# A change to a kernel

A Trainium2 kernel in Tile. Each change is traced through the code before it is run; then its result is given, and at the end why.

## The inputs

From the reference program:

~~~python
D_MODEL = 1024
BATCH = 1
SEQ = 512
DEPTH = 1
HEAD_DIM = 64
BLOCK = 128
EPS = 1e-6
NEG_INF = -1e30
SWA_Q_HEADS = 8
SWA_KV_HEADS = 2
SWA_WINDOW = 128
DIL_PATTERNS = ((128, 1), (512, 4), (2048, 16))
N_DIL = 3
DIL_HEADS = 4
SSM_GROUP = 16
SSM_GROUPS = 32
SSM_WIDTH = SSM_GROUP * SSM_GROUPS
SSM_STATE = 64
DT_MIN = 1e-3
DT_MAX = 1e-1
N_BRANCH = 3
FFN_DIM = 2816
CONV_WIDTH = 3
A_Q = SWA_Q_HEADS * HEAD_DIM
A_KV = SWA_KV_HEADS * HEAD_DIM
B_Q = N_DIL * DIL_HEADS * HEAD_DIM
B_KV = DIL_HEADS * HEAD_DIM
GATE_W = N_BRANCH * D_MODEL
IN_SPLITS = (A_Q, A_KV, A_KV, B_Q, B_KV, B_KV, SSM_WIDTH, GATE_W)
IN_WIDTH = A_Q + 2 * A_KV + B_Q + 2 * B_KV + SSM_WIDTH + GATE_W
kernel_name = "hybrid_swa_dilated_s5_gated_block"
~~~

## The kernel

This version passes the check below. Parts that the changes do not touch are left out, as marked.

~~~python
import math
from contextlib import ExitStack
import concourse.bass as bass
import concourse.tile as tile
from concourse import mybir
from concourse._compat import with_exitstack
from concourse.masks import make_identity
F32 = mybir.dt.float32
F32R = mybir.dt.float32r
I32 = mybir.dt.int32
AF = mybir.ActivationFunctionType
ALU = mybir.AluOpType
AX = mybir.AxisListType
NWARM = 32
AUX_FIRST = (20, 33, 35)
T = 512
DM = 1024
KD = DM // 128
NT = T // 128
FF = 2816
NF = FF // 128
EPS = 1e-6
NEG = -1e30
SCALE = 0.125
C_QA, C_KA, C_VA, C_QD, C_KD, C_VD, C_U, C_G = 0, 512, 640, 768, 1536, 1792, 2048, 2560
# ... lines 26 to 32 left out
):
    nc = tc.nc
    V, S, G, PE, SY = nc.vector, nc.scalar, nc.gpsimd, nc.tensor, nc.sync
    ctx.enter_context(tc.manual_schedule())
    const = ctx.enter_context(tc.tile_pool(name="const", bufs=1))
    st = ctx.enter_context(tc.tile_pool(name="st", bufs=4))
    hp_ = ctx.enter_context(tc.tile_pool(name="hT", bufs=1))
    yp = ctx.enter_context(tc.tile_pool(name="y8k", bufs=3))
    sl = ctx.enter_context(tc.tile_pool(name="sl", bufs=46))
    dr = ctx.enter_context(tc.tile_pool(name="dr", bufs=2, space=bass.MemoryType.DRAM))
    psp = ctx.enter_context(tc.tile_pool(name="psp", bufs=2, space=bass.MemoryType.PSUM))
    PSB = {"mm": 2, "sc": 2, "pt": 2, "o": 2}
    def slot(shape, dt=F32, name="s"):
        return sl.tile(shape, dt, tag="s", name=name)
    def y8(shape, dt=F32, name="y"):
        return yp.tile(shape, dt, tag="y8", name=name)
    def bank(tag, shape=(128, 512), name=None):
        return psp.tile(list(shape), F32, tag=tag, bufs=PSB[tag], name=name or tag)
    def cst(shape, name, dt=F32):
        return const.tile(shape, dt, name=name)
    def copy_act(o, i, scale=None):
        if scale is None:
            S.activation(o, i, AF.Copy)
        else:
            S.activation(o, i, AF.Copy, scale=scale)
    class Chunk:
        def __init__(self, loads, pieces):
            self.loads, self.defs, self.p = loads, pieces, {}
            self.own = pieces[0][2] is not None
        def load(self):
            self.raw = st.tile([128, 2048], F32, tag="raw", bufs=2, name="raw")
            for dst, src in self.loads:
                SY.dma_start(dst(self.raw), src)
        def split(self, i, hi_eng=None, lo_eng=None):
            shape, pairs, mk = self.defs[i]
            hi, lo = (mk or piece)(shape, "whi"), (mk or piece)(shape, "wlo")
            for view, src in pairs:
                r = src(self.raw)
                if hi_eng is None:
                    copy_act(view(hi), r)
                else:
                    hi_eng.tensor_copy(view(hi), r)
                (lo_eng or V).tensor_tensor(view(lo), r, view(hi).bitcast(F32), op=ALU.subtract)
            self.p[i] = (hi, lo)
    def piece(shape, tag):
        return st.tile(shape, F32R, tag=tag, name=tag)
    def full(t):
        return t
    def cols(w, c0, nl=1):
        def v(r):
            return r[:, :].rearrange("p (k n) -> p k n", n=256)
        wv = w.rearrange("(k p) n -> p k n", p=128)
        n = KD // nl
        c = Chunk([(lambda r, i=i: v(r)[:, i * n:i * n + n, :], wv[:, i * n:i * n + n, c0:c0 + 256])
                   for i in range(nl)],
                  [([128, 4, 256], [(lambda t: t[:, :, :], lambda r, i=i: v(r)[:, 4 * i:4 * i + 4, :])], None)
                   for i in range(2)])
        c.get = lambda k, a: tuple(t[:, k % 4, a * 128:a * 128 + 128] for t in c.p[k // 4])
        return c
    def qcols(w, cc):
        def v(r):
            return r[:, :].rearrange("p (k g n) -> p k g n", g=2, n=128)
        def src(r, i, j):
            return v(r)[:, 4 * i:4 * i + 4].rearrange("p k g (j d) -> p k j g d", j=2)[:, :, j, :, :]
# ... lines 97 to 106 left out
    def rows(nk, n, loads):
        pc = 1024 // nk
        def v(r):
            return r[:, :].rearrange("p (k n) -> p k n", n=n)
        c = Chunk([(lambda r, d=d: d(v(r)), s) for d, s in loads],
                  [([128, nk, pc], [(lambda t: t[:, :, :], lambda r, i=i: v(r)[:, :, i * pc:(i + 1) * pc])], None)
                   for i in range(n // pc)])
        def get(k, a):
            o = a * 128 % pc
            return tuple(t[:, k, o:o + 128] for t in c.p[a * 128 // pc])
        c.get = get
        return c
    def krows(w, k0, nk, c0, mk=None):
        def v(r):
            return r[:, 0:nk * 512].rearrange("p (k n) -> p k n", n=512)
        c = Chunk([(v, w.rearrange("(k p) n -> p k n", p=128)[:, k0:k0 + nk, c0:c0 + 512])],
                  [([128, 2, 512], [(lambda t: t[:, :, :], lambda r, i=i: v(r)[:, 2 * i:2 * i + 2, :])], None)
                   for i in range(nk // 2)] if mk is None else
                  [([128, 1, 512], [(lambda t: t[:, :, :], lambda r, i=i: v(r)[:, i:i + 1, :])], mk)
                   for i in range(nk)])
        n = 2 if mk is None else 1
        c.get = lambda k: tuple(t[:, k % n, :] for t in c.p[k // n])
        return c
    def mm3(ps, w, xh, xl, first, last):
        wh, wl = w
        PE.matmul(ps, wh, xh, start=first, stop=False)
        PE.matmul(ps, wh, xl, start=False, stop=False)
        PE.matmul(ps, wl, xh, start=False, stop=last)
    def mm3m(ps, xh, xl, w, first, last):
        wh, wl = w
        PE.matmul(ps, xh, wh, start=first, stop=False)
        PE.matmul(ps, xh, wl, start=False, stop=False)
        PE.matmul(ps, xl, wh, start=False, stop=last)
    def tile_mm(ps, w, c, nk, act, o=slice(0, T)):
        for k in range(nk):
            xh, xl = act(k)
            mm3(ps[:, o], w.get(k, c), xh[:, o], xl[:, o], k == 0, k == nk - 1)
# ... lines 144 to 147 left out
    def add(chunk, fn):
        units.append((chunk, fn))
        return len(units) - 1
    def before(u, *fns):
        plan.setdefault(u, []).extend(fns)
    def run(first, live):
        order, start, last = [], [], {}
        for u, (c, _) in enumerate(units):
            if id(c) not in last:
                order.append(c)
                start.append(u)
            last[id(c)] = u
        state = {"loaded": 1, "live": live}
        done = [0] * len(order)
        done[0] = len(first.defs)
        def load_to(n):
            while state["loaded"] < min(n, len(order)):
                order[state["loaded"]].load()
                state["loaded"] += 1
# ... lines 167 to 204 left out
    def emit(fn):
        if deferring[0]:
            queue.append(fn)
        else:
            fn()
    def pump(n):
        for _ in range(min(n, len(queue))):
            queue.pop(0)()
    def ts(o, i, s1, op0, s2=None, op1=None):
        if op1 is None:
            emit(lambda: V.tensor_scalar(o, i, s1, None, op0=op0))
        else:
            emit(lambda: V.tensor_scalar(o, i, s1, s2, op0=op0, op1=op1))
        return o
    def stt(o, a, s, b, op0, op1):
        emit(lambda: V.scalar_tensor_tensor(o, a, s, b, op0=op0, op1=op1))
        return o
    def tt(o, a, b, op, eng=None):
        emit(lambda: (eng or V).tensor_tensor(o, a, b, op=op))
        return o
    mhalf, epsv = cst([128, 1], "mhalf"), cst([128, 1], "epsv")
    V.memset(mhalf, -0.5)
    V.memset(epsv, EPS)
    warm = cst([128, 1], "warm")
    S.activation(warm, mhalf, AF.Tanh)
# ... lines 230 to 232 left out
    def load_x(t):
        SY.dma_start(xa[t // 2][:, t % 2, :], x[0, t * 128:(t + 1) * 128, :])
# ... lines 235 to 261 left out
    sink = cst([128, 8], "sink")
    SY.dma_start(sink, attn_sinks.to_broadcast([128, 8]))
    hT = [hp_.tile([128, KD, T], F32R, tag=n, name=n) for n in ("hTh", "hTl")]
    stat = cst([128, 32], "stat")
    def rstd_of(dst, ss):
        V.tensor_scalar(dst, ss, 1.0 / DM, EPS, op0=ALU.mult, op1=ALU.add)
        G.tensor_tensor(dst, dst, mhalf.to_broadcast(list(dst.shape)), op=ALU.pow)
    def to_hT(pair, xs, gcol, dst, tags, hook=lambda: None):
        for kk in range(KD // 2):
# ... lines 271 to 276 left out
            for k in (2 * kk, 2 * kk + 1):
                S.activation(dst[0][:, k, o], pb[:, k % 2, :], AF.Copy, scale=gcol[:, k:k + 1])
            for k in (2 * kk, 2 * kk + 1):
                V.scalar_tensor_tensor(dst[1][:, k, o], pb[:, k % 2, :], gcol[:, k:k + 1],
# ... lines 281 to 285 left out
    def square1(t):
        junk = st.tile([128, DM], F32, tag="whi", name="junk")
        S.activation(junk, xa[t // 2][:, t % 2, :], AF.Square, accum_out=stat[:, t:t + 1])
    def rstd1(t):
        rstd_of(stat[:, 4 + t:5 + t], stat[:, t:t + 1])
    def scale1(t):
        xv, rs = xa[t // 2][:, t % 2, :], stat[:, 4 + t:5 + t]
        if t % 2 == 0:
            V.tensor_scalar(xv, xv, rs, None, op0=ALU.mult)
        else:
            copy_act(xv[:, 512:], xv[:, 512:], scale=rs)
            V.tensor_scalar(xv[:, :512], xv[:, :512], rs, None, op0=ALU.mult)
    def trans1(pair, hook=lambda: None):
        to_hT(pair, [lambda k, i=i: xa[pair][:, i, k * 128:(k + 1) * 128] for i in range(2)], vcol[:, 0:8], hT,
              ("pt", "sc", "pt", "sc"), hook)
    def h_act(k):
        return hT[0][:, k, :], hT[1][:, k, :]
# ... lines 303 to 305 left out
    def u_first(c):
        for a in range(2):
            ups[c, a] = bank("mm" if c == 0 else "o")
        half = KD // 2
        for kind, ks in ((0, range(KD)), (2, range(half)), (1, range(KD)), (2, range(half, KD))):
            for a in range(2):
                for k in ks:
                    w, xa_ = cu[c].get(k, a)[kind // 2], h_act(k)[kind % 2]
                    PE.matmul(ups[c, a][:, P0_], w, xa_[:, P0_], start=kind == 0 and k == 0,
                              stop=kind == 2 and k == KD - 1)
    def u_second(c):
        if c == 0:
            uT[0] = y8([128, 4, T], name="uT")
        for a in range(2):
            tile_mm(ups[c, a], cu[c], a, KD, h_act, P1_)
            copy_act(uT[0][:, 2 * c + a, :], ups[c, a])
# ... lines 322 to 327 left out
    def masks_pool():
        G.memset(maskA, 0.0)
        G.memset(maskB, 0.0)
        for m_, strict in ((maskA, 1), (maskB, 0)):
            G.affine_select(out=m_[:, 128:256], in_=m_[:, 128:256], pattern=[[-1, 128]], base=0,
                            channel_multiplier=1, compare_op=ALU.is_ge, fill=NEG)
            G.affine_select(out=m_[:, 0:128], in_=m_[:, 0:128], pattern=[[1, 128]], base=-strict,
                            channel_multiplier=-1, compare_op=ALU.is_ge, fill=NEG)
    def masks_dve():
        V.tensor_reduce(mod4, ident[:, :].rearrange("p (a b) -> p b a", b=4), axis=AX.X, op=ALU.add)
        V.tensor_scalar(mod4, mod4, -1.0, -NEG, op0=ALU.add, op1=ALU.mult)
        V.tensor_tensor(mask2[:, :].rearrange("p (a b) -> p a b", b=4),
                        maskB[:, 128:256].rearrange("p (a b) -> p a b", b=4),
                        mod4[:, None, :].to_broadcast([128, 32, 4]), op=ALU.min)
        V.tensor_scalar(nsink, sink, -1.0, None, op0=ALU.mult)
        V.tensor_reduce(i32, ident[:, :].rearrange("p (b c) -> p c b", c=32), axis=AX.X, op=ALU.add)
    cnt = [0]
    def tiny(n=16, dt=F32):
        cnt[0] += 1
        return cst([128, n], f"t{cnt[0]}", dt)[:, :]
    MUL, ADD, SUB = ALU.mult, ALU.add, ALU.subtract
    MAGIC = 12582912.0
    ex = [tiny() for _ in range(4)]
    exi = tiny(dt=I32)
    def exact_exp(o, i):
        c, k, r, p = ex
        ts(c, i, -87.0, ALU.max, 88.0, ALU.min)
        ts(k, c, 1.0 / math.log(2.0), MUL, MAGIC, ADD)
        ts(k, k, MAGIC, SUB)
        stt(r, k, -0.693359375, c, MUL, ADD)
        stt(r, k, 2.12194440e-4, r, MUL, ADD)
        ts(p, r, 1.0 / 5040.0, MUL)
        for f in (720.0, 120.0, 24.0, 6.0, 2.0, 1.0):
            stt(p, p, 1.0 / f, r, ADD, MUL)
        ts(exi, k, 127.0, ADD, 8388608.0, MUL)
        return stt(o, p, 1.0, exi.bitcast(F32), ADD, MUL)
    def exact_sincos(sn, cs, th):
        k, r, r2, s = ex
        ts(k, th, 2.0 / math.pi, MUL, MAGIC, ADD)
        ts(k, k, MAGIC, SUB)
        stt(r, k, -1.5703125, th, MUL, ADD)
        stt(r, k, -4.837512969970703125e-4, r, MUL, ADD)
        stt(r, k, -7.549789948768648e-8, r, MUL, ADD)
        tt(r2, r, r, MUL)
        ts(s, r2, -1.9515295891e-4, MUL)
        stt(s, s, 8.3321608736e-3, r2, ADD, MUL)
        stt(s, s, -1.6666654611e-1, r2, ADD, MUL)
        stt(s, s, 1.0, r, ADD, MUL)
        c = ts(tiny(), r2, 2.443315711809948e-5, MUL)
        stt(c, c, -1.388731625493765e-3, r2, ADD, MUL)
        stt(c, c, 4.166664568298827e-2, r2, ADD, MUL)
        stt(c, c, -0.5, r2, ADD, MUL)
        ts(c, c, 1.0, ADD)
        f = ts(tiny(), k, 0.25, MUL, -0.375, ADD)
        ts(f, f, MAGIC, ADD)
        ts(f, f, MAGIC, SUB)
        q = stt(tiny(), f, -4.0, k, MUL, ADD)
        e1, e2, e3 = (ts(tiny(), q, float(v), ALU.is_equal) for v in (1, 2, 3))
        odd = tt(tiny(), e1, e3, ADD)
        even = ts(tiny(), odd, -1.0, MUL, 1.0, ADD)
        sg = tt(tiny(), e2, e3, ADD)
        ts(sg, sg, -2.0, MUL, 1.0, ADD)
        cg = tt(tiny(), e1, e2, ADD)
        ts(cg, cg, -2.0, MUL, 1.0, ADD)
        a, b = tt(tiny(), s, even, MUL), tt(tiny(), c, odd, MUL)
        tt(a, a, b, ADD)
        tt(sn, a, sg, MUL)
        a, b = tt(tiny(), c, even, MUL), tt(tiny(), s, odd, MUL)
        tt(a, a, b, ADD)
        tt(cs, a, cg, MUL)
    def cmul(o, a, b, t, eng=None):
        tt(t[0], a[0], b[0], MUL, eng)
        tt(t[1], a[1], b[1], MUL, eng)
        tt(t[2], a[0], b[1], MUL, eng)
        tt(t[3], a[1], b[0], MUL, eng)
        tt(o[0], t[0], t[1], SUB, eng)
        tt(o[1], t[2], t[3], ADD, eng)
    pcol = cst([128, 48], "pcol")
    lr, li, ld, dcol = pcol[:, 0:16], pcol[:, 16:32], pcol[:, 32:48], vcol2[:, 32:48]
    dt_, mag, sn, cs, ar, ai, fr, fi, mag4 = (tiny() for _ in range(9))
    W, Vw, V0, V0b, DI, eb, ea = [], [], [], [], [], [], []
    def bc(v):
        return v[:, :, None].to_broadcast([128, 16, 16])
    def ssm_cols():
        pp = bank("o")
        PE.transpose(pp[:, 0:48], prow, ident[0:48, 0:48])
        V.tensor_copy(pcol, pp[:, 0:48])
    def ssm_cols2():
        pp = bank("sc")
        PE.transpose(pp[:, 0:48], vrow2, ident[0:48, 0:48])
        V.tensor_copy(vcol2, pp[:, 0:48])
        V.tensor_scalar(bglu_h, vcol2[:, 8:12], 0.5, None, op0=ALU.mult)
    def ssm_scalars():
        deferring[0] = True
        exact_exp(dt_, ld)
        exact_exp(mag, tt(tiny(), lr, dt_, MUL))
        exact_sincos(sn, cs, tt(tiny(), li, dt_, MUL))
        tt(ar, mag, cs, MUL)
        tt(ai, mag, sn, MUL)
        nr = ts(tiny(), ar, -1.0, ADD)
        den = tt(tiny(), lr, lr, MUL)
        tmp = tt(tiny(), li, li, MUL)
        tt(den, den, tmp, ADD)
        emit(lambda: V.reciprocal(den, den))
        tt(fr, nr, lr, MUL)
        tt(fi, ai, lr, MUL)
        tt(tmp, ai, li, MUL)
        tt(fr, fr, tmp, ADD)
        tt(fr, fr, den, MUL)
        tmp2 = tt(tiny(), nr, li, MUL)
        tt(fi, fi, tmp2, SUB)
        tt(fi, fi, den, MUL)
        tt(mag4, mag, mag, MUL)
        tt(mag4, mag4, mag4, MUL)
        deferring[0] = False
    def ssm_phase():
        ct = [tiny() for _ in range(4)]
        def csq(a):
            o = (tiny(), tiny())
            cmul(o, a, a, ct, G)
            return o
        pw = [csq(csq((cs, sn)))]
        for _ in range(6):
            pw.append(csq(pw[-1]))
        te, ta = slot([128, 2, 16, 16], name="eb"), slot([128, 2, 16, 8], name="ea")
        tc_ = slot([128, 4, 16, 8], name="esc")
        eb.extend(te[:, i] for i in range(2))
        ea.extend(ta[:, i] for i in range(2))
        for tab, lv, p0 in ((eb, 4, 0), (ea, 3, 4)):
            G.memset(tab[0][:, :, 0:1], 1.0)
            G.memset(tab[1][:, :, 0:1], 0.0)
            for l in range(lv):
                n = 1 << l
                p = [v[:, :, None].to_broadcast([128, 16, n]) for v in pw[p0 + l]]
                cmul([tab[i][:, :, n:2 * n] for i in range(2)], [tab[i][:, :, 0:n] for i in range(2)], p,
                     [tc_[:, i, :, 0:n] for i in range(4)], G)
    wt = []
    def ssm_b():
        deferring[0] = True
        W.append(y8([128, 2, 4, 16, 16], name="W"))
        wt.extend(slot([128, 2, 16, 16], name="wt") for _ in range(2))
        cmul([W[0][:, i, 3] for i in range(2)], [b[:, :, :] for b in braw], [bc(fr), bc(fi)],
             [t[:, i] for t in wt for i in range(2)])
        for tau in (2, 1, 0):
            cmul([W[0][:, i, tau] for i in range(2)], [W[0][:, i, tau + 1] for i in range(2)], [bc(ar), bc(ai)],
                 [t[:, i] for t in wt for i in range(2)])
        deferring[0] = False
    def ssm_c():
        v0 = slot([128, 2, 16, 16], name="V0")
        for i in range(2):
            pb = bank("pt")
            for a in range(4):
                PE.transpose(pb[:, a * 128:(a + 1) * 128], craw[i][:, a].rearrange("r d p -> r (d p)"), ident)
            pbv = pb[:, :].rearrange("p (q g h) -> p q g h", g=2, h=16)
            for g in range(2):
                copy_act(v0[64 * g:64 * g + 64, i], pbv[64 * g:64 * g + 64, :, g, :])
        V0.extend(v0[:, i] for i in range(2))
        DI.append(slot([128, 16, 32], name="DI"))
        tt(DI[0], i32[:, None, :].to_broadcast([128, 16, 32]), dcol[:, :, None].to_broadcast([128, 16, 32]), MUL)
        for i in range(2):
            for g in range(2):
                p = slice(64 * g, 64 * g + 64)
                copy_act(V0b[i][p, :, g, :], V0[i][p], scale=None if i == 0 else -1.0)
    def ssm_cpow():
        Vw.append(y8([128, 2, 4, 16, 16], name="Vw"))
        vt = [slot([128, 2, 16, 16], name="vt") for _ in range(2)]
        prev = V0
        for k in range(4):
            nxt = [Vw[0][:, i, k] for i in range(2)]
            cmul(nxt, prev, [bc(ar), bc(ai)], [t[:, i] for t in vt for i in range(2)], G)
            prev = nxt
            if k in (2, 3):
                yield
    INJ, OB, TZ, US, BDs = {}, {}, {}, {}, []
    def expand(dst, src, j, scale=None):
        for g in range(2):
            p = slice(64 * g, 64 * g + 64)
            copy_act(dst[p, :, :, g, :], src[p].rearrange("p k (t j) h -> p t k j h", j=4)[:, :, :, j, :], scale=scale)
    def ssm_bd(j):
        for i in range(2):
            expand(BDs[j % 2][i], W[0][:, i], j)
        US[j] = slot([128, 4, 128], name="us")
        for tau in range(4):
            V.tensor_copy(US[j][32 * tau:32 * tau + 32],
                          uT[0][32 * j:32 * j + 32].rearrange("p t (c a) -> p t c a", a=4)[:, :, :, tau])
    def ssm_inj(j):
        bd = BDs[j % 2]
        INJ[j] = [slot([128, 4, 128], name="inj") for _ in range(2)]
        for i in range(2):
            pb = bank("pt")
            for t in range(4):
                PE.transpose(pb[:, t * 128:(t + 1) * 128],
                             bd[i][:, t].rearrange("p k g h -> p (k g h)"), ident)
            copy_act(INJ[j][i][:, :, :], pb[:, :].rearrange("p (t c) -> p t c", t=4))
        pk = bank("o", (128, 4, 32))
        for t in range(4):
            for i in range(2):
                PE.matmul(pk[:, t, :], bd[i][:, t].rearrange("p k g h -> p (k g h)"),
                          V0b[i][:, 4 * t + j].rearrange("p g h -> p (g h)"), start=(i == 0), stop=(i == 1))
        tz = TZ[j]
        for ti in range(4):
            for to in range(ti + 1, 4):
                b = 3 - (to - ti)
                copy_act(tz[32 * ti:32 * ti + 32, :, to, :], pk[32 * b:32 * b + 32, :, :])
        for ti in range(4):
            tt(tz[32 * ti:32 * ti + 32, :, ti, :], pk[96:128, :, :],
               DI[0][96:128].rearrange("p (t j) c -> p t j c", j=4)[:, :, j, :], ADD)
    def ssm_ob(j):
        for i in range(2):
            expand(OB[j][i], Vw[0][:, i], j, None if i == 0 else -1.0)
    yS = []
    Es, Xs, A4s = {}, {}, {}
    def ssm_e(j):
        def v(tab):
            return tab.rearrange("p (t j) b -> p t j b", j=4)[:, :, j, :]
        b = [v(t)[:, :, None, :].to_broadcast([128, 4, 8, 16]) for t in eb]
        a = [v(t)[:, :, :, None].to_broadcast([128, 4, 8, 16]) for t in ea]
        E = [slot([128, 4, 8, 16], name="E") for _ in range(2)]
        t0 = slot([128, 4, 8, 16], name="et")
        tt(E[0], b[0], a[0], MUL, G)
        tt(t0, b[1], a[1], MUL, G)
        tt(E[0], E[0], t0, SUB, G)
        tt(E[1], b[0], a[1], MUL, G)
        tt(t0, b[1], a[0], MUL, G)
        tt(E[1], E[1], t0, ADD, G)
        Es[j] = [e[:, :, :, :].rearrange("p t a b -> p (t a b)") for e in E]
        A4s[j] = slot([128, 4, 128], name="a4")
        V.tensor_copy(A4s[j], mag4.rearrange("p (t j) -> p t j", j=4)[:, :, j:j + 1].to_broadcast([128, 4, 128]))
        V.memset(A4s[j][:, :, 0:1], 0.0)
    def ssm_m1(j):
        Er, Ei = Es.pop(j)
        s = []
        inj = INJ.pop(j)
        for i in range(2):
            pb = bank("sc", (128, 4, 128))
            for t in range(4):
                PE.matmul(pb[:, t, :], inj[i][:, t, :], US[j][:, t, :], start=True, stop=True)
            s.append(pb[:, :, :].rearrange("p t c -> p (t c)"))
        a, b, zr, zi = (slot([128, 512], name="z")[:, :] for _ in range(4))
        tt(zr, s[0], Er, MUL)
        tt(a, s[1], Ei, MUL)
        tt(zi, s[1], Er, MUL)
        tt(b, s[0], Ei, MUL)
        tt(zr, zr, a, ADD, G)
        tt(zi, zi, b, SUB, G)
        a4 = A4s.pop(j)[:, :, :].rearrange("p t c -> p (t c)")
        V.tensor_tensor_scan(a, a4, zr, 0.0, op0=MUL, op1=ADD)
        V.tensor_tensor_scan(b, a4, zi, 0.0, op0=MUL, op1=ADD)
        X = [slot([128, 4, 128], name="X") for _ in range(2)]
        x3 = slot([128, 512], name="xt")[:, :]
        def sh(v):
            return v.rearrange("p (t c) -> p t c", c=128)[:, :, 0:127]
        for i in range(2):
            G.memset(X[i][:, :, 0:1], 0.0)
        tt(zr, a, Er, MUL)
        tt(x3, b, Ei, MUL)
        tt(X[0][:, :, 1:128], sh(zr), sh(x3), SUB, G)
        tt(zi, a, Ei, MUL)
        tt(b, b, Er, MUL)
        tt(X[1][:, :, 1:128], sh(zi), sh(b), ADD, G)
        Xs[j] = X
    def ssm_m2(j):
        if not yS:
            yS.append(y8([128, 4, T], name="yS"))
        X, tz, us, ob = Xs.pop(j), TZ.pop(j), US.pop(j), OB.pop(j)
        py = bank("o", (128, 4, 128))
        for t in range(4):
            PE.matmul(py[:, t, :], tz[:, t].rearrange("p a b -> p (a b)"), us[:, t, :], start=True, stop=False)
            for i in range(2):
                PE.matmul(py[:, t, :], ob[i][:, t].rearrange("p k g h -> p (k g h)"), X[i][:, t, :],
                          start=False, stop=(i == 1))
        for tau in range(4):
            o = yS[0][32 * j:32 * j + 32].rearrange("p t (c a) -> p t c a", a=4)[:, :, :, tau]
            if tau % 2:
                V.tensor_copy(o, py[32 * tau:32 * tau + 32])
            else:
                copy_act(o, py[32 * tau:32 * tau + 32])
    def to_nat(src, name, strided=False):
        pb = bank("pt")
        v = src[:, :].rearrange("p (i r) -> p r i", r=4) if strided else src[:, :].rearrange("p (b i) -> p b i", b=4)
        for b in range(4):
            PE.transpose(pb[:, b * 128:(b + 1) * 128], v[:, b, :], ident)
        o = slot([128, 4, 128], name=name)
        copy_act(o, pb[:, :].rearrange("p (b c) -> p b c", b=4))
        return o
    proj = {}
    def proj_unit(chunk, a, key):
        def fn():
            ps = bank("mm")
            tile_mm(ps, chunk, a, KD, h_act)
            proj[key] = slot([128, T], name="pj")
            copy_act(proj[key], ps)
        return add(chunk, fn)
    ya = []
    VA = []
    def attn_a(i):
        nk = 1 if i == 0 else 2
        k0 = 0 if i == 0 else (i - 1) * 128
        mx, nm, l, es = (cst([128, 8], f"{n}{i}") for n in ("mxA", "nmA", "lA", "esA"))
        kA = proj["kA"]
        P = {}
        for jp in range(2):
            pb = [bank("sc", (128, 2, 256)) for _ in range(2)]
            for a in range(2):
                for g in range(2):
                    p = slice(64 * g, 64 * g + 64)
                    PE.matmul(pb[g][:, a, 0:nk * 128], proj["qA", 2 * jp + a][p, i * 128:i * 128 + 128],
                              kA[p, k0:k0 + nk * 128], start=True, stop=True)
            for g in range(2):
                sm = slot([128, 2, 256], name="smA")
                for a in range(2):
                    h = g * 4 + 2 * jp + a
                    P[h] = sm[:, a, 0:nk * 128]
                    V.tensor_tensor_reduce(out=P[h], in0=pb[g][:, a, 0:nk * 128],
                                           in1=maskA[:, 256 - nk * 128:256], scale=1.0, scalar=-3e38,
                                           op0=ADD, op1=ALU.max, accum_out=mx[:, h:h + 1])
            if jp == 0:
# ... lines 645 to 648 left out
        for h in range(8):
            S.activation(P[h], P[h], AF.Exp, bias=nm[:, h:h + 1], scale=SCALE, accum_out=l[:, h:h + 1])
        tt(l, l, es, ADD)
        V.reciprocal(l, l)
# ... lines 653 to 658 left out
        for kb in range(nk):
            pTs = []
            for g in range(2):
# ... lines 662 to 665 left out
                copy_act(pT, pb)
                pTs.append(pT)
            yield
            for g in range(2):
                PE.matmul(po[64 * g:64 * g + 64, :], VA[0][:, k0 // 128 + kb, 64 * g:64 * g + 64], pTs[g],
                          start=(kb == 0), stop=(kb == nk - 1), skip_group_check=True)
        pov = po[:, :].rearrange("p (j q) -> p j q", j=4)
        o = slice(i * 128, i * 128 + 128)
        copy_act(ya[0][:, :, o], pov)
        tt(ya[1][:, :, o], pov, ya[0][:, :, o].bitcast(F32), SUB)
        yield
    zh, zl, yc = {}, {}, []
    GC = math.sqrt(2.0 / math.pi)
    def gelu(t):
        y = yS[0][:, t, :]
        a = slot([128, T], name="ge")
        S.activation(a, y, AF.Square, scale=math.sqrt(0.044715))
        stt(a, a, 1.0, y, ADD, MUL)
        yield
        S.activation(a, a, AF.Tanh, scale=GC)
        stt(y, a, 1.0, y, ADD, MUL)
        yield
        zh[t], zl[t] = slot([128, T], F32R, name="zh"), slot([128, T], F32R, name="zl")
        copy_act(zh[t], y)
        tt(zl[t], y, zh[t][:, :].bitcast(F32), SUB)
        yield
    def glu_unit(chunk, t):
        def fn():
            if not yc:
                yc.extend(y8([128, 4, T], F32R, name=f"yc{i}") for i in range(2))
            ps = bank("mm")
            tile_mm(ps, chunk, t, 4, lambda k: (zh[k], zl[k]))
            a = slot([128, T], name="gl")
            S.activation(a, ps, AF.Tanh, bias=bglu_h[:, t:t + 1], scale=0.25)
            stt(a, a, 1.0, yS[0][:, t, :], ADD, MUL)
            copy_act(yc[0][:, t, :], a, scale=0.25)
            stt(yc[1][:, t, :], a, 0.25, yc[0][:, t, :].bitcast(F32), MUL, SUB)
        return add(chunk, fn)
    yb = {}
    VB = {}
    def r4(v):
        return v.rearrange("p (i r) -> p r i", r=4)
    def attn_b(hp):
        mx, nm, l = (cst([128, 3, 4, 2], f"{n}{hp}") for n in ("mxB", "nmB", "lB"))
        kB = proj["kB", hp]
        P0 = {}
        for ip in range(2):
            pb = [bank("sc", (128, 2, 256)) for _ in range(2)]
            for a in range(2):
                i = 2 * ip + a
                nk, k0 = (1, 0) if i == 0 else (2, (i - 1) * 128)
                for e in range(2):
                    p = slice(64 * e, 64 * e + 64)
                    PE.matmul(pb[e][:, a, 0:nk * 128], proj["qB", 0, hp][p, i * 128:i * 128 + 128],
                              kB[p, k0:k0 + nk * 128], start=True, stop=True)
            for e in range(2):
                sm = slot([128, 2, 256], name="smB0")
                for a in range(2):
# ... lines 724 to 726 left out
                    V.tensor_tensor_reduce(out=P0[i, e], in0=pb[e][:, a, 0:nk * 128],
                                           in1=maskB[:, 256 - nk * 128:256], scale=1.0, scalar=-3e38,
                                           op0=ADD, op1=ALU.max, accum_out=mx[:, 0, i, e:e + 1])
            if ip == 0:
# ... lines 731 to 733 left out
        for i in range(4):
            for e in range(2):
                v = P0[i, e]
                S.activation(v, v, AF.Exp, bias=nm[:, 0, i, e:e + 1], scale=SCALE, accum_out=l[:, 0, i, e:e + 1])
        nl = cst([128, 4, 2, 2], f"nlB{hp}")
        V.tensor_copy(nl[:, :, 0, :], nm[:, 0])
        V.tensor_copy(nl[:, :, 1, :], l[:, 0])
        d1 = dr.tile([T, 4], F32, tag="d1", name="d1")
        nlp = cst([128, 4, 2, 2], f"nlpB{hp}")
        SQ = G
# ... lines 744 to 749 left out
        for g in (1, 2):
            mk = maskB[:, 128:256] if g == 1 else mask2[:, :]
            pb = [bank("sc", (128, 4, 128)) for _ in range(2)]
            for r in range(4):
                for e in range(2):
                    p = slice(64 * e, 64 * e + 64)
                    PE.matmul(pb[e][:, r, :], r4(proj["qB", g, hp][p, :])[:, r, :], r4(kB[p, :])[:, r, :],
                              start=True, stop=True)
            for e in range(2):
                sm = slot([128, 4, 128], name="smB1")
                for r in range(4):
                    V.tensor_tensor_reduce(out=sm[:, r, :], in0=pb[e][:, r, :], in1=mk, scale=1.0, scalar=-3e38,
                                           op0=ADD, op1=ALU.max, accum_out=mx[:, g, r, e:e + 1])
                P12[g, e] = sm
            ts(nmf[:, g, :], mxf[:, g, :], -SCALE, MUL)
            for e in range(2):
                for r in range(4):
                    v = P12[g, e][:, r, :]
                    S.activation(v, v, AF.Exp, bias=nm[:, g, r, e:e + 1], scale=SCALE,
                                 accum_out=l[:, g, r, e:e + 1])
            yield
# ... lines 771 to 777 left out
        ew = cst([128, 3, 8], f"ewB{hp}")
        tt(ew, mn[:, None, :].to_broadcast([128, 3, 8]), nf, SUB)
        S.activation(ew, ew, AF.Exp)
        tt(lf, lf, ew, MUL)
        tt(mn, lf[:, 0, :], lf[:, 1, :], ADD)
        tt(mn, mn, lf[:, 2, :], ADD)
        V.reciprocal(mn, mn)
        tt(ew, ew, mn[:, None, :].to_broadcast([128, 3, 8]), MUL)
        d2 = dr.tile([T, 2], F32, tag="d2", name="d2")
        SQ.dma_start(d2[:, :].rearrange("(i r) e -> i (r e)", r=4), ew[:, 0, :])
# ... lines 788 to 801 left out
        for e in range(2):
# ... lines 803 to 806 left out
            copy_act(pT, pb)
            pTs.append(pT)
        for i in range(4):
            for e in range(2):
# ... lines 811 to 814 left out
        for r in range(4):
            for e in range(2):
                PE.matmul(r4(po[64 * e:64 * e + 64, :])[:, r, :], VB[hp][1][:, r, 64 * e:64 * e + 64],
                          pTs[e][:, r * 128:(r + 1) * 128], start=(r == 0), stop=False, skip_group_check=True)
        for kb in range(2):
            pTs = []
            first = 1 if kb == 0 else 0
            for e in range(2):
# ... lines 823 to 827 left out
                copy_act(pT[:, first * 128:], pb[:, first * 128:])
                pTs.append(pT)
            yield
            for i in range(first, 4):
                for e in range(2):
                    vb = i - 1 if kb == 0 else i
                    PE.matmul(po[64 * e:64 * e + 64, i * 128:(i + 1) * 128],
                              VB[hp][0][:, vb, 64 * e:64 * e + 64], pTs[e][:, i * 128:(i + 1) * 128],
                              start=False, stop=(kb == 1 and i == 3), skip_group_check=True)
        yb[hp] = [slot([128, T], F32R, name="yb") for _ in range(2)]
        copy_act(yb[hp][0], po)
        tt(yb[hp][1], po, yb[hp][0][:, :].bitcast(F32), SUB)
        yield
    m, th = {}, {}
    def gate_unit(chunk, a, b, d):
        def fn():
            ps = bank("mm")
            tile_mm(ps, chunk, a, KD, h_act)
            t = slot([128, T], name="th")
            S.activation(t, ps, AF.Tanh, scale=0.5)
            if b == 0:
                m[d] = t
            else:
                th[b, d] = t
        return add(chunk, fn)
    def gate_chunks(b):
        return [cols(w_in[0], C_G + b * DM + c * 256) for c in range(4)]
# ... lines 855 to 871 left out
    def mix(d):
        mh[d], ml[d] = slot([128, T], F32R, name="mh"), slot([128, T], F32R, name="ml")
        copy_act(mh[d], m[d], scale=0.5)
        stt(ml[d], m[d], 0.5, mh[d][:, :].bitcast(F32), MUL, SUB)
    def branch_units(nk, loads, act, b):
        n = 2048 // nk
        us_ = []
        for c in range(DM // n):
            ch = rows(nk, n, loads(c * n, n))
            for a in range(n // 128):
                us_.append(branch_unit(ch, a, nk, act, b, c * (n // 128) + a))
        return us_
    x1 = []
# ... lines 885 to 888 left out
    def h2_act(k):
        return h2[0][:, k, :], h2[1][:, k, :]
    def residual(t, half, ps, sq):
        o = slice(half * 512, half * 512 + 512)
        v = x1[t // 2][:, t % 2, o]
        tt(v, v, ps, ADD)
        S.activation(ps, v, AF.Square, accum_out=sq[:, half * 4 + t:half * 4 + t + 1])
    def rms(t, sq):
        r = sq[:, 8 + t:9 + t]
        tt(r, sq[:, t:t + 1], sq[:, 4 + t:5 + t], ADD)
        rstd_of(r, r)
        return r
# ... lines 901 to 926 left out
    def norm2(pair, tags):
        if not h2:
            h2.extend(hp_.tile([128, KD, T], F32R, tag=n, name=n + "2") for n in ("hTh", "hTl"))
        to_hT(pair, [lambda k, x_=xs[2 * pair + i]: x_[k // 4][:, k % 4 * 128:k % 4 * 128 + 128] for i in range(2)],
              vcol2[:, 0:8], h2, tags)
    cpar = cst([128, 4, NF * 2], "cpar")
    cws = []
    def conv_load():
        for i in range(2):
            cws.append(slot([88, 128], name="cw"))
            for a in range(2):
                k = 2 * i + a
                src = conv_w[0, k] if k < 3 else conv_b[0]
                SY.dma_start(cws[i][44 * a:44 * a + 44, :], src.rearrange("(k p) -> k p", p=128))
    def conv_params():
        for i in range(2):
            pb = bank("pt")
            PE.transpose(pb[:, 0:88], cws[i], ident[0:88, 0:88])
            V.tensor_copy(cpar[:, 2 * i:2 * i + 2, :].rearrange("p a k -> p (a k)"), pb[:, 0:88])
    def conv(dst, ps, f):
        S.activation(dst, ps, AF.Identity, bias=cpar[:, 3, f:f + 1], scale=cpar[:, 2, f:f + 1])
        stt(dst[:, 1:T], ps[:, 0:T - 1], cpar[:, 1, f:f + 1], dst[:, 1:T], MUL, ADD)
        stt(dst[:, 2:T], ps[:, 0:T - 2], cpar[:, 0, f:f + 1], dst[:, 2:T], MUL, ADD)
    gh, gl, cc = {}, {}, []
    fps = {}
    def up_use(c, a, val):
        ps = fps.pop((c, a, val))
        if not cc:
            cc.append(y8([128, 4, T], name="cc"))
        f = 2 * c + a
        g, v = cc[0][:, a, :], cc[0][:, 2 + a, :]
        if not val:
            conv(g, ps, f)
            later.append(lambda: S.activation(g, g, AF.Silu))
            return
        conv(v, ps, NF + f)
        def product():
            tt(v, v, g, MUL)
            gh[f], gl[f] = slot([128, T], F32R, name="gh"), slot([128, T], F32R, name="gl")
            copy_act(gh[f], v)
            later.append(lambda: tt(gl[f], v, gh[f][:, :].bitcast(F32), SUB))
        later.append(product)
    def up_unit(chunk, c, a, val, o, tag):
        def fn():
            if o.start == 0:
                fps[c, a, val] = bank(tag, name="up")
            tile_mm(fps[c, a, val], chunk, a, KD, h2_act, o)
            if o.stop == T:
                up_use(c, a, val)
        return fn
    gfin = []
    def load_gfin():
        gfin.append(hp_.tile([128, DM], F32, tag="hTh", name="gfin"))
        SY.dma_start(gfin[0], norm_final[None, :].to_broadcast([128, DM]))
    DTAG = (("sc", "sc", "pt", "pt"), ("mm", "mm", "o", "o"))
    def down_unit(chunk, half, k0, n):
        def fn():
# ... lines 984 to 997 left out
            for t, k, c in order:
# ... lines 999 to 1006 left out
                mm3m(ps, gh[kk][:, o], gl[kk][:, o], w, starts, stops)
                if not stops:
                    continue
                if kk < NF - 1:
                    y = x1[t // 2][:, t % 2, 512:1024]
                    tt(y, y, ps, ADD)
                    continue
                if half == 0:
                    residual(t, half, acc[t], fss)
                    row = x1[t // 2][:, t % 2, whole]
                    stt(fss[:, 8 + t:9 + t], fss[:, t:t + 1], 1.0 / DM, epsv, MUL, ADD)
                    tt(row, row, gfin[0][:, whole], MUL, G)
                    continue
                y, oc = x1[t // 2][:, t % 2, 512 + c.start:512 + c.stop], cc[0][:, t, c]
                ss = fss[:, 4 + t:5 + t] if c.start == 0 else fss[:, 12:13]
                tt(y, y, ps, ADD)
                S.activation(ps, y, AF.Square, accum_out=ss)
                for f in rest[:1] if final and t == NT - 1 else rest[:]:
                    rest.remove(f)
                    f()
                tt(oc, y, gfin[0][:, 512 + c.start:512 + c.stop], MUL, G if t < NT - 2 else V)
                parts.append(ss)
                if c.stop == 512:
                    for ss in parts:
                        ms = fss[:, 8 + t:9 + t]
                        stt(ms, ss, 1.0 / DM, ms, MUL, ADD)
                    parts.clear()
                    finish(t)
        return fn
    parts, rest = [], []
    def finish(t):
        ms, row, y = fss[:, 8 + t:9 + t], x1[t // 2][:, t % 2, 0:512], cc[0][:, t, :]
        G.tensor_tensor(ms, ms, mhalf, op=ALU.pow)
        def first():
            copy_act(row, row, scale=ms)
            SY.dma_start(out[0, t * 128:(t + 1) * 128, 0:512], row)
        def second():
            ts(y, y, ms, MUL)
            SY.dma_start(out[0, t * 128:(t + 1) * 128, 512:1024], y)
        rest.extend((first, second))
        if t == NT - 1:
            first()
            second()
        elif t < NT - 2:
            rest.pop(0)()
    wup = bank("o", name="wup")
    for i in range(NWARM):
        PE.transpose(wup[:, 0:128], ident, ident)
    masks_pool()
    for i in range(2):
        V0b.append(slot([128, 16, 2, 16], name="V0b"))
        G.memset(V0b[i], 0.0)
    for j in range(2):
        BDs.append([slot([128, 4, 4, 2, 16], name="bd") for _ in range(2)])
        for i in range(2):
            G.memset(BDs[j][i], 0.0)
    pv = bank("o")
    PE.transpose(pv[:, 0:8], vrow, ident[0:8, 0:8])
    square1(0)
    rstd1(0)
    scale1(0)
    square1(1)
    rstd1(1)
    cu[0].split(0, V, G)
    scale1(1)
    V.tensor_copy(vcol, pv[:, 0:8])
    cu[0].split(1, V, G)
    ssm_scalars()
    trans1(0)
    V.tensor_copy(prow[32:48, :].rearrange("q (g p) -> q g p", g=2), lrow[32:48, :, None].to_broadcast([16, 2, 64]))
    for t in (2, 3):
        square1(t)
        rstd1(t)
        scale1(t)
    u_first(0)
    V.tensor_copy(vrow2[32:48, :].rearrange("q (b c) -> q b c", b=4), drow[32:48, None, :].to_broadcast([16, 4, 32]))
    cu[1].split(0, V, G)
    cu[1].split(1, V, G)
    ssm_cols()
    trans1(1, lambda: pump(2))
    for j in range(4):
        OB[j] = [slot([128, 4, 4, 2, 16], name="ob") for _ in range(2)]
        TZ[j] = slot([128, 4, 4, 32], name="tz")
        for t in (*OB[j], TZ[j]):
            G.memset(t, 0.0)
    masks_dve()
    u_first(1)
    ssm_cols2()
    ssm_c()
    pump(36)
    u_second(0)
    add(cu[1], lambda: u_second(1))
    for c in range(2):
        ch = qcols(w_in[0], c)
        for a in range(2):
            proj_unit(ch, a, ("qA", 2 * c + a))
    ch = cols(w_in[0], C_KA)
    proj_unit(ch, 0, "kA")
    proj_unit(ch, 1, "vA")
    for c, ch in enumerate(gate_chunks(0)):
        for a in range(2):
            gate_unit(ch, a, 0, 2 * c + a)
    for c0, key in ((C_KD, lambda a: ("kB", a)), (C_QD, lambda a: ("qB", 0, a)), (C_VD, lambda a: ("vB", a)),
                    (C_QD + 256, lambda a: ("qB", 1, a)), (C_QD + 512, lambda a: ("qB", 2, a))):
        ch = cols(w_in[0], c0)
        for a in range(2):
            proj_unit(ch, a, key(a))
    def loads_a(c0, n):
        v = w_branch_a[0].rearrange("(g j d) n -> g d j n", g=2, j=4)
        return [(lambda r, g=g: r[64 * g:64 * g + 64, :, :], v[g][:, :, c0:c0 + n]) for g in range(2)]
    branch_units(4, loads_a, lambda k: (ya[0][:, k, :], ya[1][:, k, :]), 0)
    for c, ch in enumerate(gate_chunks(1)):
        for a in range(2):
            gate_unit(ch, a, 1, 2 * c + a)
    gc = gate_chunks(2)
    for c, ch in enumerate(gc[:2]):
        for a in range(2):
            gate_unit(ch, a, 2, 2 * c + a)
    ch = rows(4, 512, [(lambda r: r, w_glu[0].rearrange("(k p) n -> p k n", p=128))])
    for t in range(4):
        glu_unit(ch, t)
    wb = w_branch_b[0].rearrange("(k p) n -> p k n", p=128)
    branch_units(2, lambda c0, n: [(lambda r: r, wb[:, :, c0:c0 + n])], lambda k: (yb[k][0], yb[k][1]), 1)
    for c, ch in enumerate(gc[2:]):
        for a in range(2):
            gate_unit(ch, a, 2, 4 + 2 * c + a)
    wc = w_branch_c[0].rearrange("(k p) n -> p k n", p=128)
    branch_units(4, lambda c0, n: [(lambda r: r, wc[:, :, c0:c0 + n])],
                 lambda k: (yc[0][:, k, :], yc[1][:, k, :]), 2)
    u_out = len(units)
    mk = lambda shape, tag: slot(shape, F32R, name="wo")
    ko = [krows(w_out[0], 4 * (i % 2), 4, 512 * (i // 2), mk if i < 2 else None) for i in range(4)]
    for pair, half, last in ((0, 0, False), (0, 1, True), (1, 1, False), (1, 0, True)):
        for ci in range(2):
            add(ko[2 * half + ci], out_unit(ko[2 * half + ci], pair, half, ci, last))
    for u, i, n in ((63, 0, 1), (64, 0, 2), (65, 0, 3), (66, 0, 4), (66, 1, 1), (67, 1, 2), (68, 1, 3), (69, 1, 4),
                    (69, 2, 1), (70, 2, 2), (71, 3, 1), (72, 3, 2)):
        early.setdefault(u, []).append((ko[i], n))
    u_up = len(units)
    for c in range(NF // 2):
        cg, cv = cols(w_up[0], c * 256), cols(w_up[0], FF + c * 256)
        for o in ((P0_, P1_) if c == 0 else (slice(0, T),)):
            for val, ch in enumerate((cg, cv)):
                for a in range(2):
                    add(ch, up_unit(ch, c, a, val, o, ("mm", "o")[val]))
    u_down = len(units)
    for half in range(2):
        k0 = 0
        for n in (2, 4, 4, 4, 4, 4):
            ch = krows(w_down[0], k0, n, half * 512)
            add(ch, down_unit(ch, half, k0, n))
            k0 += n
    def st_(g):
        return lambda: next(g)
    CP = ssm_cpow()
    A = [attn_a(i) for i in range(4)]
    B = [attn_b(i) for i in range(2)]
    before(0, lambda: pump(99), ssm_b, lambda: pump(6), ssm_phase)
    before(1, lambda: pump(9))
    before(2, lambda: pump(9))
    before(3, lambda: ssm_bd(0))
    before(4, lambda: ssm_inj(0), lambda: ssm_bd(1), lambda: ssm_e(0), st_(CP))
    before(5, lambda: ssm_inj(1), lambda: ssm_bd(2))
    before(6, lambda: ssm_inj(2), lambda: ssm_bd(3), lambda: ssm_m1(0), st_(CP), lambda: ssm_e(1))
    before(7, lambda: ssm_inj(3), st_(A[0]))
    before(8, lambda: VA.append(to_nat(proj["vA"], "VA")), lambda: ssm_ob(0), st_(A[0]))
    before(9, lambda: ssm_m2(0), lambda: ssm_ob(1), lambda: ssm_m1(1), lambda: ssm_e(2))
    before(10, lambda: ssm_ob(2), st_(A[0]), st_(A[1]))
    before(11, lambda: ssm_ob(3), st_(A[0]), st_(A[1]))
    before(12, lambda: ssm_m2(1), lambda: ssm_m1(2), lambda: ssm_e(3))
    before(13, st_(A[1]), st_(A[2]))
    before(14, st_(A[1]), st_(A[2]))
    before(15, st_(A[1]), lambda: ssm_m2(2), lambda: ssm_m1(3))
    before(16, st_(A[2]), st_(A[3]))
    before(17, st_(A[2]), st_(A[3]))
    before(18, st_(A[2]), lambda: ssm_m2(3))
    before(19, st_(A[3]))
    before(20, st_(A[3]), lambda: VB.setdefault(0, [to_nat(proj["vB", 0], "VB0")]))
    before(21, st_(A[3]), lambda: VB[0].append(to_nat(proj["vB", 0], "VB1", True)))
    before(22, lambda: VB.setdefault(1, [to_nat(proj["vB", 1], "VB0")]))
    before(23, lambda: VB[1].append(to_nat(proj["vB", 1], "VB1", True)))
    for u, h in ((25, 0), (26, 0), (28, 0), (30, 0), (31, 1), (32, 1), (33, 0), (34, 1), (35, 0), (36, 0), (36, 1),
                 (37, 0), (38, 0), (39, 1), (41, 1), (42, 1), (43, 1), (44, 1)):
        before(u, st_(B[h]))
    for t in range(4):
        g = gelu(t)
        for i in range(3):
            before(37 + t + i, st_(g))
    before(27, conv_load)
    before(30, conv_params)
    before(u_out + 2, lambda: S.activation(warm, mhalf, AF.Silu))
    before(u_out + 5, lambda: norm2(0, ("pt", "o", "pt", "o")))
    before(u_up + 2, lambda: norm2(1, ("pt", "sc", "pt", "sc")))
    before(u_down + 1, load_gfin)
    run(cu[1], 2)
_INS = ['x', 'norm_mix', 'w_in', 'attn_sinks', 'ssm_lambda_re', 'ssm_lambda_im', 'ssm_log_dt', 'ssm_b_re',
        'ssm_b_im', 'ssm_c_re', 'ssm_c_im', 'ssm_d', 'w_glu', 'b_glu', 'w_branch_a', 'w_branch_b', 'w_branch_c',
        'w_out', 'norm_ffn', 'w_up', 'conv_w', 'conv_b', 'w_down', 'norm_final']
_OUTS = [((1, 512, 1024), 'float32')]
def kernel(**inputs):
    import numpy as _np
    import concourse.bacc as _bacc
    import concourse.tile as _tile
    from concourse import mybir as _mybir
    from concourse.bass_utils import run_bass_kernel_spmd as _run
    nc = _bacc.Bacc("TRN2", target_bir_lowering=False, num_devices=1)
    arrays, args = {}, []
    for name in _INS:
        a = _np.ascontiguousarray(inputs[name])
        arrays[f"in_{name}_dram"] = a
        args.append(nc.dram_tensor(f"in_{name}_dram", a.shape, _mybir.dt.from_np(a.dtype), kind="ExternalInput").ap())
    for i, (shape, dtype) in enumerate(_OUTS):
        dt = _mybir.dt.from_np(_np.dtype(dtype))
        args.append(nc.dram_tensor(f"out_{i}_dram", shape, dt, kind="ExternalOutput").ap())
    with _tile.TileContext(nc) as tc:
        hybrid_block(tc, *args)
    r = _run(nc, [arrays], core_ids=[0])
    return r.results[0]["out_0_dram"]
~~~

## The check

Each version is built for the chip and then run in the instruction-level simulator with its race detector on. The run must end, and the outputs must be finite and agree with the reference within bounds. A version can fail by a data race, a semaphore race, a deadlock, NaN or inf, wrong values, a read of memory that it has not written, or a refusal by the build. The simulator fills memory that was never written with NaN and refuses most reads of bytes that still belong to an earlier tile. Tile gives a tile its slot at its first write; tiles of one tag take their slots in the order in which the code first writes them, while other ready work may be reordered; a deadlock over slots is found when the kernel is built.

## Change 1, to the kernel above

~~~diff
--- before.py
+++ after.py
@@ -404,7 +404,9 @@
         tt(o[1], t[2], t[3], ADD, eng)
     pcol = cst([128, 48], "pcol")
     lr, li, ld, dcol = pcol[:, 0:16], pcol[:, 16:32], pcol[:, 32:48], vcol2[:, 32:48]
-    dt_, mag, sn, cs, ar, ai, fr, fi, mag4 = (tiny() for _ in range(9))
+    dt_, mag, ar, ai, fr, fi, mag4 = (tiny() for _ in range(7))
+    cssn = tiny(32)
+    cs, sn = cssn[:, 0:16], cssn[:, 16:32]
     W, Vw, V0, V0b, DI, eb, ea = [], [], [], [], [], [], []
     def bc(v):
         return v[:, :, None].to_broadcast([128, 16, 16])
@@ -441,14 +443,18 @@
         tt(mag4, mag4, mag4, MUL)
         deferring[0] = False
     def ssm_phase():
-        ct = [tiny() for _ in range(4)]
+        ct, sq = tiny(), tiny(32)
         def csq(a):
-            o = (tiny(), tiny())
-            cmul(o, a, a, ct, G)
+            o = tiny(32)
+            tt(sq, a, a, MUL, G)
+            tt(ct, a[:, 0:16], a[:, 16:32], MUL, G)
+            tt(o[:, 0:16], sq[:, 0:16], sq[:, 16:32], SUB, G)
+            tt(o[:, 16:32], ct, ct, ADD, G)
             return o
-        pw = [csq(csq((cs, sn)))]
+        pk = [csq(csq(cssn))]
         for _ in range(6):
-            pw.append(csq(pw[-1]))
+            pk.append(csq(pk[-1]))
+        pw = [(v[:, 0:16], v[:, 16:32]) for v in pk]
         te, ta = slot([128, 2, 16, 16], name="eb"), slot([128, 2, 16, 8], name="ea")
         tc_ = slot([128, 4, 16, 8], name="esc")
         eb.extend(te[:, i] for i in range(2))
@@ -1049,6 +1055,13 @@
             second()
         elif t < NT - 2:
             rest.pop(0)()
+    for j in range(4):
+        OB[j] = [slot([128, 4, 4, 2, 16], name="ob") for _ in range(2)]
+        TZ[j] = slot([128, 4, 4, 32], name="tz")
+        for t in OB[j]:
+            V.memset(t, 0.0)
+        S.activation(TZ[j][:, :, :, :].rearrange("p a b c -> p (a b c)"), epsv.to_broadcast([128, 512]), AF.Copy,
+                     scale=0.0)
     wup = bank("o", name="wup")
     for i in range(NWARM):
         PE.transpose(wup[:, 0:128], ident, ident)
@@ -1084,11 +1097,6 @@
     cu[1].split(1, V, G)
     ssm_cols()
     trans1(1, lambda: pump(2))
-    for j in range(4):
-        OB[j] = [slot([128, 4, 4, 2, 16], name="ob") for _ in range(2)]
-        TZ[j] = slot([128, 4, 4, 32], name="tz")
-        for t in (*OB[j], TZ[j]):
-            G.memset(t, 0.0)
     masks_dve()
     u_first(1)
     ssm_cols2()
@@ -1165,24 +1173,23 @@
     before(1, lambda: pump(9))
     before(2, lambda: pump(9))
     before(3, lambda: ssm_bd(0))
-    before(4, lambda: ssm_inj(0), lambda: ssm_bd(1), lambda: ssm_e(0), st_(CP))
-    before(5, lambda: ssm_inj(1), lambda: ssm_bd(2))
-    before(6, lambda: ssm_inj(2), lambda: ssm_bd(3), lambda: ssm_m1(0), st_(CP), lambda: ssm_e(1))
-    before(7, lambda: ssm_inj(3), st_(A[0]))
-    before(8, lambda: VA.append(to_nat(proj["vA"], "VA")), lambda: ssm_ob(0), st_(A[0]))
-    before(9, lambda: ssm_m2(0), lambda: ssm_ob(1), lambda: ssm_m1(1), lambda: ssm_e(2))
-    before(10, lambda: ssm_ob(2), st_(A[0]), st_(A[1]))
-    before(11, lambda: ssm_ob(3), st_(A[0]), st_(A[1]))
-    before(12, lambda: ssm_m2(1), lambda: ssm_m1(2), lambda: ssm_e(3))
-    before(13, st_(A[1]), st_(A[2]))
-    before(14, st_(A[1]), st_(A[2]))
-    before(15, st_(A[1]), lambda: ssm_m2(2), lambda: ssm_m1(3))
-    before(16, st_(A[2]), st_(A[3]))
+    before(4, lambda: ssm_inj(0), lambda: ssm_e(0), st_(CP))
+    before(6, lambda: ssm_bd(1))
+    before(7, lambda: ssm_inj(1), st_(A[0]), st_(CP))
+    before(8, lambda: VA.append(to_nat(proj["vA"], "VA")), st_(A[0]))
+    before(9, lambda: ssm_m1(0), lambda: ssm_e(1))
+    before(10, st_(A[0]), st_(A[1]), lambda: ssm_ob(0))
+    before(11, st_(A[0]), st_(A[1]), lambda: ssm_bd(2))
+    before(12, lambda: ssm_m2(0), lambda: ssm_m1(1), lambda: ssm_e(2))
+    before(13, st_(A[1]), st_(A[2]), lambda: ssm_inj(2), lambda: ssm_ob(1))
+    before(14, st_(A[1]), st_(A[2]), lambda: ssm_bd(3))
+    before(15, st_(A[1]), lambda: ssm_m2(1), lambda: ssm_m1(2), lambda: ssm_e(3))
+    before(16, st_(A[2]), st_(A[3]), lambda: ssm_inj(3), lambda: ssm_ob(2))
     before(17, st_(A[2]), st_(A[3]))
-    before(18, st_(A[2]), lambda: ssm_m2(3))
-    before(19, st_(A[3]))
+    before(18, st_(A[2]), lambda: ssm_m2(2), lambda: ssm_m1(3))
+    before(19, st_(A[3]), lambda: ssm_ob(3))
     before(20, st_(A[3]), lambda: VB.setdefault(0, [to_nat(proj["vB", 0], "VB0")]))
-    before(21, st_(A[3]), lambda: VB[0].append(to_nat(proj["vB", 0], "VB1", True)))
+    before(21, st_(A[3]), lambda: VB[0].append(to_nat(proj["vB", 0], "VB1", True)), lambda: ssm_m2(3))
     before(22, lambda: VB.setdefault(1, [to_nat(proj["vB", 1], "VB0")]))
     before(23, lambda: VB[1].append(to_nat(proj["vB", 1], "VB1", True)))
     for u, h in ((25, 0), (26, 0), (28, 0), (30, 0), (31, 1), (32, 1), (33, 0), (34, 1), (35, 0), (36, 0), (36, 1),
~~~

### Trace

1. The hunks in the diff's order.
   - Scalars: `cs` and `sn` become halves of `cssn = tiny(32)`; this touches pool `const`.
   - `ssm_phase`: `csq` squares a packed 32-column value with four GpSimd ops in place of six. The scratch is `ct` [128,16] and `sq` [128,32]; `pw` is rebuilt from slices.
   - The `OB`/`TZ` block: 12 tiles of tag `s` move ahead of `wup`. `OB` is zeroed by `V.memset` and `TZ` by a ScalarE Copy with scale 0.0. The GpSimd memsets after `trans1(1, ...)` are removed.
   - Plan: `ssm_bd`, `ssm_inj`, `ssm_ob`, `ssm_m1`, `ssm_m2`, `ssm_e` and the second step of `CP` move to other units. This touches tags `s`, `y8`, `pt`, `sc` and `o`.

2. Is `cssn` written before its first read, with the right halves? `exact_sincos(sn, cs, ...)` ends with `tt(sn, a, sg, MUL)` and `tt(cs, a, cg, MUL)`. Both are queued under `deferring[0] = True`. The exponentials queue 28 ops, the sincos 36, and the rest about 19, which gives about 83. `before(0, lambda: pump(99), ssm_b, ..., ssm_phase)` empties that queue before `ssm_phase` runs. The real part is columns 0:16 and the imaginary part 16:32. Closed by `pump(99)`.

3. Is the packed square equal to the old one? Old: o0 = a0·a0 − a1·a1 and o1 = a0·a1 + a1·a0. New: `sq` holds both squares, `o[:, 0:16]` takes their difference, and `o[:, 16:32]` takes `ct + ct`. These are the same numbers. The operands are fp32 SBUF tiles, which GpSimd can access. The reuse of `sq` and `ct` over eight calls is a tracked dependency on tiles. `pk` gets 1 + 6 = 7 entries. The tables read indices 0..3 (`lv` 4, `p0` 0) and 4..6 (`lv` 3, `p0` 4), so the last index is 6 and in range. `v[:, :, None].to_broadcast([128, 16, n])` receives a 16-wide slice as before. `const` shrinks: four scratch tiles and sixteen outputs become two scratch tiles and eight outputs of double width.

4. Are the new clears legal and complete? `V.memset(epsv, EPS)` is written earlier than the moved block. The activation reads `epsv.to_broadcast([128, 512])`, and `TZ[j]` rearranged is 4·4·32 = 512 columns, so the shapes agree. By the Trainium skill's page "ScalarE: Activation LUTs", an ACTIVATE is func(scale·in + bias); 1e-6·0 is 0, finite. `OB` is 4·4·2·16 = 512 fp32 and is fully cleared by VectorE. Every later partial write (`expand`, the `tz` copies) lands on zeroed bytes. The removed GpSimd memsets carried the dependency to those same later writers, and the new clears carry it now.

5. Do the moved SSM stages keep producer before consumer?
   - j=0: bd at 3, inj and e at 4, m1 at 9, ob at 10, m2 at 12.
   - j=1: bd at 6, inj at 7, e at 9, m1 at 12, ob at 13, m2 at 15.
   - j=2: bd at 11, e at 12, inj at 13, m1 at 15, ob at 16, m2 at 18.
   - j=3: bd at 14, e at 15, inj at 16, m1 at 18, ob at 19, m2 at 21.

   The `BDs[j % 2]` sets are refilled at 11 (set 0, last read by inj(0) at 4) and 14 (set 1, last read by inj(1) at 7). `Vw` gets powers 0..2 at the first `st_(CP)` (unit 4) and power 3 at the second (unit 7), before `ssm_ob(0)` at 10. All dictionary pops find their keys. Data order closes.

6. Does the later placement overfill tag `y8`? `yp = ... tile_pool(name="y8k", bufs=3)`, and every `y8` call uses `tag="y8"`. Visible tiles around here are `uT[0] = y8([128, 4, T])`, `W.append(y8(...))`, `Vw.append(y8(...))` and `yS.append(y8([128, 4, T], name="yS"))`. The last is taken up in the first `ssm_m2`. So `yS` is a fourth tile on three slots, and one of the first three must be dead by then.
   - Last read of `uT[0]`: `V.tensor_copy(US[j][...], uT[0][...])` in `ssm_bd(3)`.
   - Last read of `W[0]`: `expand(BDs[j % 2][i], W[0][:, i], j)` in `ssm_bd(3)`, on ScalarE.
   - Last read of `Vw[0]`: `expand(OB[j][i], Vw[0][:, i], j, ...)` in `ssm_ob(3)`.

7. The old plan under that count: `ssm_bd(3)` ran before unit 6, so `uT` and `W` were both dead when `ssm_m2(0)` wrote `yS` before unit 9. Live tiles then were `Vw` and `yS`, with a slot to spare. This agrees with the version that passes.

8. The new plan under that count: before unit 12, `ssm_m2(0)` runs first. At that point `ssm_bd(3)` (unit 14) and `ssm_ob(1..3)` (13, 16, 19) are still to come. `uT`, `W` and `Vw` hold all three slots. The first write of `yS` is the tau = 0 `copy_act(o, py[...])` on ScalarE, followed by tau = 1 `V.tensor_copy(o, py[...])` on VectorE. The ScalarE write needs a slot.
   - A slot from `W` needs `ssm_bd(3)`'s `copy_act` expands, which stand behind this write on ScalarE.
   - A slot from `uT` needs `ssm_bd(3)`'s VectorE copies, which stand behind the tau = 1 copy on VectorE, itself into the same unplaced `yS`.
   - A slot from `Vw` needs `ssm_ob(3)`, behind on ScalarE.

   The PSUM page states that ScalarE and VectorE queues are strict FIFO, so no later reader overtakes once issued in this order.

9. Could the builder move `ssm_bd(3)` forward and escape? The code enters `tc.manual_schedule()`, whose name and the hand-placed plan indicate written order. The body of `run` is partly left out, but `before(u, ...)` appends functions per unit and unit 14 follows unit 12. The tiles are not aliased: `uT`, `W`, `Vw` and `yS` are four distinct `y8` calls. With written order the wait closes on itself.

10. Can another `y8` tile alter this? The allocation of `ya` and `xa` is left out. Additional live tiles in this tag could only make it tighter or block sooner; none can supply a fourth slot. Tag `s` (46 slots) cannot be totalled because of the omitted lines, and its outcome is not needed.

11. PSUM tags: `ssm_inj` takes one `pt` and one `o`, `ssm_m1` takes two `sc`, and `ssm_m2` takes one `o`, each emptied inside its own function. Across the yields of `attn_a`, the allocation of `po` is omitted, so nothing is concluded there.

12. Weighing: the arithmetic, the clears and the stage order hold. The fault is lifetime. `ssm_m2(0)` at 12 wants a fourth `y8` slot while `ssm_bd(3)` at 14 still has to read two of the three occupants and `ssm_ob(3)` at 19 the third. In written order this is certain, and such a slot cycle is found at build. The forecast is a deadlock over slots. The remaining doubt is whether the builder may reorder past the manual order.

Verdict before the run: it deadlocks (chance of passing: 4 in 100).

### Result

The version deadlocked.

~~~text
DeadlockException: Deadlock detected!
Tile ya0_1348 (needed by I-1418, InstActivation from kernel.py::55) is waiting for a slot of tag 'y8' of pool 'y8k' (bufs=3); all of that tag's slots are held by Vw_986, W_659, uT_557.
Tile raw_1493 (needed by I-1494, InstDMACopy from kernel.py::65) is waiting for a slot of tag 'raw' (without tag= or offset=, a tile's tag is its name) of pool 'st' (bufs=2); all of that tag's slots are held by raw_1197, raw_1346.
Tile sc_1513 (needed by I-1514, InstMatmult from kernel.py::570) is waiting for a slot of tag 'sc' (without tag= or offset=, a tile's tag is its name) of pool 'psp' (bufs=2); all of that tag's slots are held by sc_1420, sc_1421.
If the tiles on a line above must be live at the same time, raise bufs= for their tag or give some of them another tag.
  line 1228, in kernel: with _tile.TileContext(nc) as tc:
~~~

## Trying a fix

Steps 6 to 8 name the right tag and occupants, but expect `yS` at unit 12. The message shows an earlier arrival: `ya0_1348`, written by I-1418, finds `Vw_986`, `W_659` and `uT_557` in all three `y8` slots. That is likely the fourth `st_(A[0])`, at unit 11. The change put `ssm_bd(2)` behind it and `ssm_bd(3)` at 14, both readers of `uT` and `W`. The `raw` and `sc` lines are likely consequences. `yS` at 12 would next need the slot of `Vw`, read until `ssm_ob(3)` at 19. A repair must end two of `uT`, `W` and `Vw` in time for `ya0` and its partner and the third in time for `yS`, as long as all of them stay in tag `y8`. Moving only those readers, with the `ssm_inj` calls between them, needs no memory and leaves `ssm_m1`, `ssm_m2` and `ssm_e` where the change put them.

~~~diff
--- before.py
+++ after.py
@@ -1176,17 +1176,18 @@
     before(4, lambda: ssm_inj(0), lambda: ssm_e(0), st_(CP))
     before(6, lambda: ssm_bd(1))
-    before(7, lambda: ssm_inj(1), st_(A[0]), st_(CP))
-    before(8, lambda: VA.append(to_nat(proj["vA"], "VA")), st_(A[0]))
+    before(7, lambda: ssm_inj(1), st_(A[0]), st_(CP), lambda: ssm_bd(2))
+    before(8, lambda: ssm_inj(2), lambda: ssm_bd(3), lambda: ssm_inj(3),
+           lambda: VA.append(to_nat(proj["vA"], "VA")), st_(A[0]))
     before(9, lambda: ssm_m1(0), lambda: ssm_e(1))
-    before(10, st_(A[0]), st_(A[1]), lambda: ssm_ob(0))
-    before(11, st_(A[0]), st_(A[1]), lambda: ssm_bd(2))
+    before(10, st_(A[0]), st_(A[1]), lambda: ssm_ob(0), lambda: ssm_ob(1))
+    before(11, lambda: ssm_ob(2), lambda: ssm_ob(3), st_(A[0]), st_(A[1]))
     before(12, lambda: ssm_m2(0), lambda: ssm_m1(1), lambda: ssm_e(2))
-    before(13, st_(A[1]), st_(A[2]), lambda: ssm_inj(2), lambda: ssm_ob(1))
-    before(14, st_(A[1]), st_(A[2]), lambda: ssm_bd(3))
+    before(13, st_(A[1]), st_(A[2]))
+    before(14, st_(A[1]), st_(A[2]))
     before(15, st_(A[1]), lambda: ssm_m2(1), lambda: ssm_m1(2), lambda: ssm_e(3))
-    before(16, st_(A[2]), st_(A[3]), lambda: ssm_inj(3), lambda: ssm_ob(2))
+    before(16, st_(A[2]), st_(A[3]))
     before(17, st_(A[2]), st_(A[3]))
     before(18, st_(A[2]), lambda: ssm_m2(2), lambda: ssm_m1(3))
-    before(19, st_(A[3]), lambda: ssm_ob(3))
+    before(19, st_(A[3]))
     before(20, st_(A[3]), lambda: VB.setdefault(0, [to_nat(proj["vB", 0], "VB0")]))
     before(21, st_(A[3]), lambda: VB[0].append(to_nat(proj["vB", 0], "VB1", True)), lambda: ssm_m2(3))
~~~

`uT` and `W` end at unit 8 and `Vw` at unit 11, so `ya0`, its partner and `yS` each find a slot. Tag `s` is the risk: two `US` tiles and the `INJ` pairs come sooner, while `ssm_inj(2)` and `ssm_inj(3)` retire `BDs`, `V0b` and `DI`. Counted from printed lines, the peak is about 45 of 46, in `ssm_m1(0)` at unit 9. Left-out allocations in `attn_a` are the remaining doubt, but a pass is likely. Chance of passing: 85 in 100.

The patched version passed the check.

The patched version passed; it was not run on a chip. The patch cures the fault for the check, keeping the later `ssm_m1`, `ssm_m2` and `ssm_e`. It takes back part of the delay of `ssm_bd(2)`, `ssm_bd(3)`, `ssm_inj(2)`, `ssm_inj(3)`, `ssm_ob(1)` and `ssm_ob(2)`, and all of the delay of `ssm_ob(3)`; `ssm_bd(1)`, `ssm_inj(1)` and `ssm_ob(0)` stay where the change put them. "A repair must end" holds only with three `y8` slots and the `A[0]` steps kept in place. "with the `ssm_inj` calls between them": `ssm_inj(3)` follows `ssm_bd(3)`; its move was not tested alone. "needs no memory": no pool grows, but `US` and `INJ` tiles live earlier. The count of 45 rests partly on left-out lines.

## Why change 1 failed

A tile takes its slot at its first write, and a slot frees only after its holder's last use. If every use that could free a slot stands behind that first write, on its engine in written order that `tc.manual_schedule()` keeps or by a dependency, the order closes on itself. Here I-1418 is the ScalarE copy into `ya0`. In written order the last reads of `W` and `Vw` are ScalarE copies behind it. The last read of `uT` is a VectorE copy behind `tt(ya[1][:, :, o], ...)`, which reads `ya0`. Before the change, `ssm_bd(3)` in unit 6 and `ssm_ob(3)` ahead of `st_(A[0])` in unit 11 protected these lines.

On a chip. The build stops while the instructions are being ordered, so no program exists and nothing reaches a chip.

The trace in hindsight. The forecast was right. Steps 6 and 8 decided it, by setting three slots against last readers that come after one more tile's first write. The tile that the trace named, `yS`, was not the first to block. Step 6, "`yS` is a fourth tile on three slots": the fourth is `ya0`, likely one unit earlier, and `yS` comes after it. Step 12 repeats this with "`ssm_m2(0)` at 12 wants a fourth `y8` slot". Step 10 left `ya` open because its allocation is omitted, and rightly said that such a tile could block sooner. Step 11, "`ssm_inj` takes one `pt`": it takes two, one per `i`. The result settles step 9's doubt: reordering gave no escape. The pass of the patched version shows that tag `s`, which step 10 did not total, fits with the `ssm_bd` and `ssm_inj` calls moved forward.

To carry over. When a plan under `tc.manual_schedule()` delays the last readers of tiles in a tag with few slots, list every tile of that tag in first-write order, and check that the last use of the tile whose slot each new one needs does not stand behind the new one's first write, on its engine or by a dependency.
